# A change to a kernel

A Trainium2 kernel in raw Bass. Each change is traced through the code before it is run; then its result is given, and at the end why.

## The inputs

From the reference program:

~~~python
D_MODEL = 2048
BATCH = 1
SEQ = 256
DEPTH = 2
DEC_BATCH = 8
DEC_SEQ = 8
PAST_LEN = 2048
PAGE_SIZE = 128
N_META = 16
EPS = 1e-6
MLSTM_HEADS = 4
MLSTM_DV = D_MODEL // MLSTM_HEADS
MLSTM_DK = MLSTM_DV // 2
MLSTM_CHUNK = 64
QK_WIDTH = MLSTM_HEADS * MLSTM_DK
V_WIDTH = MLSTM_HEADS * MLSTM_DV
MLSTM_IN_WIDTH = 2 * QK_WIDTH + 2 * V_WIDTH + 2 * MLSTM_HEADS
POOL_WINDOWS = (2, 4, 8, 16)
POOL_GROUPS = len(POOL_WINDOWS)
POOL_GROUP_DIM = D_MODEL // POOL_GROUPS
POOL_PAD = max(POOL_WINDOWS) - 1
D_FF = (8 * D_MODEL // 3 + 127) // 128 * 128
CONV_WIDTH = 3
CONV_PAD = CONV_WIDTH - 1
N_MLSTM_LAYERS = (DEPTH + 1) // 2
N_POOL_LAYERS = DEPTH // 2
kernel_name = 'mlstm_pool_hybrid_decode_step'
~~~

The reference program's inputs, by name, type and shape:

~~~text
x_prompt: float32 [1, 256, 2048]
x_sample: float32 [8, 8, 2048]
state_mlstm_C: float32 [1, 8, 4, 256, 512]
state_mlstm_n: float32 [1, 8, 4, 256]
state_mlstm_m: float32 [1, 8, 4]
state_pool: float32 [1, 8, 15, 2048]
state_ffn_conv: float32 [2, 8, 2, 5504]
meta_tokens: float32 [16, 2048]
norm_mix: float32 [2, 2048]
norm_ffn: float32 [2, 2048]
norm_final: float32 [2048]
w_mlstm_in: float32 [1, 2048, 6152]
b_mlstm_gate: float32 [1, 8]
g_mlstm_out: float32 [1, 2048]
w_mlstm_out: float32 [1, 2048, 2048]
w_pool: float32 [1, 4, 512, 512]
pool_scale: float32 [1, 2048]
w_up: float32 [2, 2048, 11008]
conv_w: float32 [2, 3, 5504]
conv_b: float32 [2, 5504]
w_down: float32 [2, 5504, 2048]
~~~

## The kernel

This version passes the check below. Parts that the changes do not touch are left out, as marked.

~~~python
from contextlib import ExitStack
import concourse.bass as bass
from concourse import mybir
F32 = mybir.dt.float32
F32R = mybir.dt.float32r
ALU = mybir.AluOpType
ACT = mybir.ActivationFunctionType
P = 128
D = 2048
KT = D // P
META, SEQ = 16, 256
NP = META + SEQ
NB, NS = 8, 8
T = NP + NB * NS
H, DK, DV = 4, 256, 512
QK_W = H * DK
V_W = H * DV
EPS = 1e-6
F = 5504
FT = F // P
TOK = [(0, 128), (128, 128), (256, T - 256)]
TL = TOK[2][1]
PADW = 15
CW = 512
SLOTS = 4
TA = 3 * 128
STRIPS, PER = 4, 2
X0, X1, X2, XW = 0, NP, NP + NP - 128, NP + NP - 128 + 128
SPANS = [(0, P), (P - PADW, P), (2 * P - 2 * PADW, T - 2 * P + 2 * PADW)]
OUTS = [(META - 2, P), (P, 2 * P - PADW), (2 * P - PADW, T)]
# ... lines 31 to 36 stand in the diff
N_PASS = FT // PASS_T
C_PASS = 4 * (KT // 2) + 4 * (PASS_T // 2)
# ... lines 39 to 55 left out
        self.eng, self.sem, self.base, self.n = eng, sem, 0, 0
# ... lines 57 to 65 left out
def wait_apart(eng, passed, semaphore, value):
    eng.wait_ge(semaphore, value)
    eng.sem_inc(passed, 1)
def program(nc, I, O):
    with ExitStack() as ctx:
        def sb(name, shape, dt=F32):
            return ctx.enter_context(nc.sbuf_tensor(name, shape, dt))
        def sem(name):
            return ctx.enter_context(nc.semaphore(name))
        bank = [ctx.enter_context(nc.psum_tensor(f"bank{i}", [P, 512], F32)) for i in range(8)]
        SA, SB = bank[0:4], bank[4:8]
        YB = [SA[2], SA[3], SA[0], SA[1]] + SB
        x = sb("x", [P, KT, T])
        xh = sb("xh", [P, KT, T], F32R)
        xl = sb("xl", [P, KT, T], F32R)
# ... lines 81 to 85 left out
        ident = sb("ident", [P, P])
        ones = sb("ones", [P, P])
        mask = sb("mask", [P, XW])
        par = sb("par", [P, 7 * KT])
        cpar = sb("cpar", [P, 2, 4, FT])
        cp = sb("cp", [P, 4, PASS_T])
        rbc = sb("rbc", [P, T])
        eps = sb("eps", [P, 1])
        warm = sb("warm", [P, 1])
        warm_pool = sb("warm_pool", [P, 1])
        nT = sb("nT", [P, 2, NB, H])
        nP = sb("nP", [P, 2, H])
        mrows = sb("mrows", [32 + H, T])
        mtrow = sb("mtrow", [H, T])
        mrow, mm = mrows[0:H, :], mrows[32:32 + H, :]
        negeye = sb("negeye", [H, H])
        gcol = sb("gcol", [P, 3, 2, H])
        hcol = sb("hcol", [P, 3, 2])
        mb = sb("mb", [P, NB, H])
        mbh = sb("mbh", [P, NB])
# ... lines 106 to 112 stand in the diff
        area = sb("area", [P, AREA])
        def view(at, n, parts=P):
            assert at + n <= AREA
            return area[0:parts, at:at + n]
        at = 0
# ... lines 118 to 124 left out
        X = view(5184, XW)
        PS0 = view(5728, TA)
        PS1 = view(6112, 256)
        PS2 = view(6368, P)
# ... lines 129 to 133 left out
        WI = view(8550, NB * NS)
# ... lines 135 to 138 left out
        def owned(ap, n=32):
            return ap.rearrange("p (s c) -> p s c", c=n)[:, :, n - 16:]
        xtok = view(0, 3 * D).rearrange("p (s n) -> p s n", n=D)
        ptok = view(6144, P, 7 * KT)
# ... lines 143 to 150 stand in the diff
        Tt = view(1416, 4 * GW).rearrange("p (f t) -> p f t", t=GW)
        Sp = view(2832, 4 * T).rearrange("p (f t) -> p f t", t=T)
# ... lines 153 to 160 left out
        band, mixer, at = [], [], 9716
# ... lines 162 to 165 left out
        past = view(at, 4 * (OUTS[2][1] - OUTS[2][0]), NB * PADW).rearrange("p (w n) -> p w n", w=4)
        pbuf = view(13000, D, NB * PADW)
# ... lines 168 to 174 stand in the diff
        hi_done, lo_done, chunk_used = sem("hi_done"), sem("lo_done"), sem("chunk_used")
        evac = sem("accumulator_read")
        dve_step, pool_step = sem("dve_step"), sem("pool_step")
        in_par, in_gate = sem("in_par"), sem("in_gate")
# ... lines 179 to 185 stand in the diff
        wgg_ready, gates_mm = sem("wgg_ready"), sem("gates_mm")
        row_abs, row_exp, row_ln, rows_ready = sem("row_abs"), sem("row_exp"), sem("row_ln"), sem("rows_ready")
        gcol_mm, gcol_a, gcol_em = sem("gcol_mm"), sem("gcol_a"), sem("gcol_em")
        mrow_ready, mb_ready, mb_read = sem("mrow_ready"), sem("mb_ready"), sem("mb_read")
        x_exp, pm_ready, qm_ready = sem("x_exp"), sem("pm_ready"), sem("qm_ready")
        s_ready, kt_ready, ps_ready, ktok_ready = sem("s_ready"), sem("kt_ready"), sem("ps_ready"), sem("ktok_ready")
# ... lines 192 to 196 left out
        wsum_ready, ps_clear, cleared = sem("wsum_ready"), sem("ps_clear"), sem("cleared")
        sp_passed = sem("sp_passed")
        e_zero, cnew_ready, c_updated = sem("e_zero"), sem("cnew_ready"), sem("c_updated")
# ... lines 200 to 215 left out
        w_in = I["w_mlstm_in"][0].rearrange("(k p) n -> p k n", p=P)
# ... lines 217 to 221 left out
        def _(sp):
            def chunk(c, k, parts):
                s = k % SLOTS
                if not (isinstance(c, int) and c + k < SLOTS):
                    sp.wait_ge(lo_done, c + (k - SLOTS + 1))
                for to, src in parts:
                    sp.dma_start(to(w_raw[:, s]), src).then_inc(raw_landed[s], 16)
# ... lines 229 to 231 left out
            def one_row(w, k0, c0):
# ... lines 233 to 255 stand in the diff
                sp.dma_start(bg[32:32 + H, :], I["b_mlstm_gate"][0, H:2 * H].rearrange("(h a) -> h a", a=1)).then_inc(in_gate, 16)
# ... lines 257 to 262 stand in the diff
                        wait_apart(sp, sp_passed, kt_ready, h + 1)
                        wait_apart(sp, sp_passed, qm_ready, h + 1)
                    elif not isinstance(h, int):
                        sp.wait_ge(c_stored[b], 16 * h)
# ... lines 267 to 275 stand in the diff
                            if isinstance(h, int):
                                sp.wait_ge(gcol_mm, 1)
# ... lines 278 to 356 left out
        def _(pe):
# ... lines 358 to 362 left out
            def gemm(banks, c, k0, nkt, nt, xhi, xlo, c0, free=None, guard=None, fresh=None, amid=None):
                for i in range((nkt + 1) // 2):
# ... lines 365 to 370 left out
                    for t in range(nt):
                        if i == 0 and free:
                            free(t)
                        if i == 0 and guard and t in guard:
                            pe.wait_ge(*guard[t])
# ... lines 376 to 378 left out
                                                 kt == 0, kt == nkt - 1)
# ... lines 380 to 416 stand in the diff
            def new_states(h, e):
                def products(r):
                    i, k = r // 2, r % 2
                    if r == 0:
                        pe.wait_ge(evac, e)
                        pe.wait_ge(wkb_ready, h + 1)
                    else:
                        pe.wait_ge(c_updated, 16 * h + 4 * r)
                    for s in range(STRIPS):
                        own = slice(32 * s, 32 * s + 32)
                        pe.matmul(SB[s][:, :], wkb[own, i, k * P:(k + 1) * P], vtok[own, 2, :],
                                  start=True, stop=True).then_inc(cnew_ready, 1)
# ... lines 429 to 459 stand in the diff
                        for k in range(2):
                            m_ = pe.matmul(out, qk[:, 2 + k, s * P:(s + 1) * P], qk[:, k, t0:t1],
                                           start=(k == 0), stop=(k == 1))
                    m_.then_inc(s_ready, 1)
                    for k in range(2):
                        for s in range(3):
                            m_ = pe.transpose(SA[1 + k][:, s * P:(s + 1) * P], qk[:, 2 + k, s * P:(s + 1) * P], ident[:, :])
                    m_.then_inc(kt_ready, 1)
                def values():
                    pe.wait_ge(evac, e + 8)
# ... lines 470 to 509 left out
                def hidden():
                    pe.wait_ge(n_read, h + 1)
                    pe.wait_ge(hn_ready, 3 * h + 3)
                    for s, (t0, n) in enumerate(((0, P), (P, P), (2 * P, P))):
# ... lines 514 to 520 stand in the diff
                for k in range(2):
                    pe.wait_ge(wkp_ready, h + 1)
                    pe.wait_ge(evac, e + (8 + (1, 4)[k]))
# ... lines 524 to 527 left out
                guard = {2: (cst_ready, 2 * h + 1), 3: (cst_ready, 2 * h + 2)}
                for n in range(4):
                    gemm((SA, SB)[n % 2], c, 24 + 2 * n, 4, 4, hh, hl, 0,
                         free=after(e + 4 + 4 * n) if n >= 2 else None, guard=guard if n == 0 else None,
                         fresh=(lambda kt: pe.wait_ge(hl_ready, 4 * h + (kt + 2))) if n == 0 else None)
# ... lines 533 to 596 left out
            def pooling():
                turn(1)
# ... lines 599 to 605 stand in the diff
                    used = pe.matmul(out, squares[2][:, 3, cols], one, start=False, stop=False)
                    m_ = pe.matmul(out, sums[2][:, cols], one, start=False, stop=True)
                used.then_inc(st_squ, 2)
# ... lines 609 to 680 left out
        def _(act):
            def hi(c, k):
                s = k % SLOTS
                if isinstance(c, int) and c + k >= C_END:
                    return
                act.wait_ge(raw_landed[s], c * 8 + 32 * (k // SLOTS + 1))
                if not (isinstance(c, int) and c + k < SLOTS):
                    act.wait_ge(chunk_used, c + (k - SLOTS + 1))
                nc.scalar.activation(w_hi[:, s], w_raw[:, s], ACT.Copy).then_inc(hi_done, 1)
            def his(c, k0, k1):
                for k in range(k0, k1):
                    hi(c, k)
            def turned(i):
                n, s = i // 3, i % 3
                if i == 2:
                    act.wait_ge(tail_stored[0], 32 * (N_PASS + 1))
                    act.wait_ge(tail_stored[1], 32 * N_PASS)
                act.wait_ge(xt_mm, i + 1)
                nc.scalar.activation(XT[s][:, n * CW:(n + 1) * CW], SA[i % 4][0:SPANS[s][1], :], ACT.Copy).then_inc(xt_read[0], 1)
# ... lines 700 to 734 stand in the diff
                for b in range(i, NB, PER):
                    act.wait_ge(c_updated, 16 * h + 8 * (i + 1))
                    act.dma_start(O["C_sample"][0][b].rearrange("h (k p) v -> p (h k) v", p=P)[:, bass.ds(2 * h, 2), :],
# ... lines 738 to 755 stand in the diff
                                              SA[1 + k][:, 0:TA].rearrange("p (s n) -> p s n", n=P), ACT.Copy)
# ... lines 757 to 911 left out
        def _(dve):
            step = Chain(dve, dve_step)
            V = nc.vector
            def lo(c, k):
                s = k % SLOTS
                if isinstance(c, int) and c + k >= C_END:
                    return
                dve.wait_ge(hi_done, c + (k + 1))
                V.tensor_tensor(w_lo[:, s], w_raw[:, s], w_hi[:, s].bitcast(F32), ALU.subtract).then_inc(lo_done, 1)
            def los(c, k0, k1):
                for k in range(k0, k1):
                    lo(c, k)
            def x_low(stage, gain, c0, k0, k1):
                for kt in range(k0, k1):
                    dve.wait_ge(xh_done, stage * KT + kt + 1)
                    V.scalar_tensor_tensor(xl[:, kt, c0:], x[:, kt, c0:], par[:, gain * KT + kt:gain * KT + kt + 1],
                                           xh[:, kt, c0:].bitcast(F32), ALU.mult, ALU.subtract).then_inc(xl_done, 1)
            def inv_rms(k):
                dve.wait_ge(rt_ready, k)
                V.reciprocal(rbc[:, :], sums[k - 1]).then_inc(r_ready, 1)
                dve.wait_ge(r_ready, k)
# ... lines 933 to 965 stand in the diff
            step(V.tensor_tensor(row[8][h4], row[1][h4], row[7][h4], ALU.subtract))
            step(V.tensor_copy(row[4][h4], row[8][h4]))
# ... lines 968 to 970 left out
            step(V.tensor_tensor(mtrow[:, :], row[7][h4], mrow[:, :], ALU.add))
            for to, src in ((rpad[0], row[8][h4]), (rpad[1], mtrow[:, :])):
# ... lines 973 to 1006 stand in the diff
                    if t < 2:
                        V.scalar_tensor_tensor(qk[:, t, 0:NP], SA[t][:, 0:NP], DK ** -0.5, rbc[:, 0:NP], ALU.mult, ALU.mult)
                        V.scalar_tensor_tensor(owned(qk[:, t, 2 * P:]), owned(SA[t][:, NP:T], 16), DK ** -0.5,
                                               owned(rbc[:, NP:], 16), ALU.mult, ALU.mult).then_inc(evac, 1)
                    else:
                        V.tensor_tensor(qk[:, t, 0:NP], SA[t][:, 0:NP], rbc[:, 0:NP], ALU.mult)
# ... lines 1013 to 1018 stand in the diff
                def of(ap, i):
                    return ap[:, :, :].rearrange("p k (s c) -> p k s c", c=32)[:, :, :, META + NS * i:META + NS * i + NS]
# ... lines 1021 to 1026 left out
                step.sync()
                for i in range(PER):
# ... lines 1029 to 1035 stand in the diff
                    dve.wait_ge(ps_clear, h)
                V.tensor_tensor(PS0[:, 0:NP], SA[0][:, X0:X1], X[:, X0:X1], ALU.mult)
                V.tensor_tensor(PS1[:, 0:NP - P], SA[0][:, X1:X2], X[:, X1:X2], ALU.mult)
                V.tensor_tensor(PS2, SA[3][:, 0:P], X[:, X2:XW], ALU.mult).then_inc(ps_ready, 1)
                los(c, 14, 19)
                dve.wait_ge(chunk_used, c + 16)
                for t in range(4):
                    V.tensor_tensor(v[:, t, 0:NP], SB[t][:, 0:NP], rbc[:, 0:NP], ALU.mult)
                    V.tensor_tensor(owned(v[:, t, 2 * P:]), owned(SB[t][:, NP:T], 16), owned(rbc[:, NP:], 16),
                                    ALU.mult).then_inc(evac, 1)
# ... lines 1046 to 1086 left out
                for f in range(4):
                    dve.wait_ge(sig_done, 4 * h + (2, 3, 3, 4)[f])
                    V.scalar_tensor_tensor(hf[:, f, 0:NP], SB[f][:, 0:NP], gh[:, f:f + 1], o[:, f, 0:NP], ALU.mult, ALU.mult)
                    V.scalar_tensor_tensor(owned(hf[:, f, NP:], 16), owned(SB[f][:, 2 * P:TA]), gh[:, f:f + 1],
                                           owned(o[:, f, NP:], 16), ALU.mult, ALU.mult).then_inc(hf_ready, 1)
# ... lines 1092 to 1095 left out
                for n in range(4):
                    los(c, 28 + 2 * n, 30 + 2 * n)
                    dve.wait_ge(chunk_used, c + (26 + 2 * n))
# ... lines 1099 to 1104 stand in the diff
                    for s in range(STRIPS):
                        b = PER * s + i
                        dve.wait_ge(cnew_ready, 16 * h + (4 * r + s + 1))
                        V.scalar_tensor_tensor(Cr[b][:, k], Cr[b][:, k], WI[:, NS * b + NS - 1:NS * b + NS],
                                               SB[s][:, :], ALU.mult, ALU.add).then_inc(c_updated, 1)
# ... lines 1110 to 1169 left out
            def turned(i):
                n, s = i // 3, i % 3
                if i == 5:
                    dve.wait_ge(tail_stored[0], 32 * (N_PASS + 1))
                    dve.wait_ge(tail_stored[1], 32 * N_PASS)
                dve.wait_ge(xt_mm, i + 1)
                V.tensor_copy(XT[s][:, n * CW:(n + 1) * CW], SA[i % 4][0:SPANS[s][1], :]).then_inc(xt_read[1], 1)
# ... lines 1177 to 1237 left out
        def _(pool):
# ... lines 1239 to 1242 left out
            G.affine_select(out=ident[:, :], in_=ident[:, :], compare_op=ALU.not_equal, fill=1.0, base=0,
                            pattern=[[-1, P]], channel_multiplier=1).then_inc(consts, 1)
# ... lines 1245 to 1256 stand in the diff
            step(G.affine_select(out=negeye[:, :], in_=negeye[:, :], compare_op=ALU.not_equal, fill=-1.0, base=0,
# ... lines 1258 to 1264 left out
            for s in range(STRIPS):
                at = X2 + 32 * s
                own = mask[:, at + META:at + 32].rearrange("p (b s) -> p b s", s=NS)
                G.affine_select(out=own, in_=own, compare_op=ALU.is_ge, fill=0.0, base=-META - 32 * s,
                                pattern=[[-NS, PER], [0, NS]], channel_multiplier=1)
                if s:
# ... lines 1271 to 1291 stand in the diff
                pool.wait_ge(pm_ready, h + 1)
# ... lines 1293 to 1405 left out
def kernel(**inputs):
# ... lines 1407 to 1410 left out
    arrays, I, O = {}, {}, {}
# ... lines 1412 to 1414 left out
        I[name] = nc.dram_tensor(f"in_{name}", a.shape, mybir.dt.from_np(a.dtype), kind="ExternalInput").ap()
    for name, shape in OUTPUTS:
        O[name] = nc.dram_tensor(f"out_{name}", shape, F32, kind="ExternalOutput").ap()
# ... lines 1418 to 1420 left out
~~~

## The check

Each version is built for the chip and then run in the instruction-level simulator with its race detector on. The run must end, and the outputs must be finite and agree with the reference within bounds. A version can fail by a data race, a semaphore race, a deadlock, NaN or inf, wrong values, a read of memory that it has not written, or a refusal by the build. The simulator fills memory that was never written with NaN and refuses most reads of bytes that still belong to an earlier tile.

## Change 1, to the kernel above

~~~diff
--- before.py
+++ after.py
@@ -31,6 +31,7 @@
 WINDOWS = (2, 4, 8, 16)
 GW = 2 + NP + NB * (2 + NS)
 BIG = -1.0e38
+PIECES = (slice(0, D // 4), slice(D // 4, D // 2), slice(D // 2, D))
 C_HEAD = 3 * (KT // 2) + 4 * 2
 C_FFN0 = H * C_HEAD
 PASS_T = 8
@@ -106,7 +107,9 @@
         nh = sb("nh", [P, 2, NB])
         gh = sb("gh", [P, 4])
         bg = sb("bg", [36, 1])
-        rc = sb("rc", [P, 16])
+        parts = sb("parts", [P, 3, 3])
+        rtok = sb("rtok", [P, 3, 3])
+        pick = sb("pick", [P, 36])
         stat = sb("stat", [P, 8, 3])
         nt2 = sb("nt2", [P, 2, NB])
         AREA = 16550
@@ -143,8 +146,10 @@
         ctok = view(6272, 4 * P, 86).rearrange("p (s n) -> p s n", n=P)
         ntok = view(6784, DK, NB * H)
         wgr = view(8614, KT * 8).rearrange("p (k n) -> p k n", n=8)
-        wgg = view(8742, KT * 36).rearrange("p (k n) -> p k n", n=36)
-        sqr = view(9318, 4 * T).rearrange("p (s n) -> p s n", n=T)
+        wgg = view(8742, KT * 32).rearrange("p (k n) -> p k n", n=32)
+        spent = view(9318, D // 2)
+        rdiag = view(8038, 3 * P).rearrange("p (s n) -> p s n", n=P)
+        gsum = view(15670, T)
         row = [view(10662 + i * T, T, 36) for i in range(12)]
         rpad = [view(7528 + i * P, P, H) for i in range(2)]
         E = view(0, 4 * GW).rearrange("p (f t) -> p f t", t=GW)
@@ -168,7 +173,7 @@
         ytok = view(7668, 3 * D).rearrange("p (s n) -> p s n", n=D)
         nsto = view(5620, DK, NB * H)
         npst = view(5876, DK, H)
-        sums = [view(15670, T), view(14758, T)] + [view(15670, T)] * 3
+        sums = {k: view(14758 if k == 1 else 15670, T) for k in range(1, 5)}
         def seqs(ap, pad=0):
             return ap.rearrange("p (b s) -> p b s", s=NS + pad)[:, :, pad:]
         raw_landed = [sem(f"raw_landed{s}") for s in range(SLOTS)]
@@ -179,7 +184,9 @@
         in_x = [sem(f"in_x{s}") for s in range(3)]
         consts, warmed = sem("consts"), sem("warmed")
         pe_passed, pool_passed = sem("pe_passed"), sem("pool_passed")
-        st_tr, st_ev = sem("start_transposed"), sem("start_read")
+        st_tr, st_ev, st_eva = sem("start_transposed"), sem("start_read_vector"), sem("start_read_scalar")
+        in_tab, row_sq, row_sum, rdiag_ready = sem("in_tables"), sem("rows_squared"), sem("rows_summed"), sem("rdiag_ready")
+        rbc_mm, gates_read, gates_sum = sem("rbc_mm"), sem("gates_read"), sem("gates_sum")
         st_sq, st_squ = sem("square_ready"), sem("square_used")
         xh_done, xl_done = sem("xh_done"), sem("xl_done")
         ssq_ready, rms_mm, rt_ready, r_ready = sem("ssq_ready"), sem("rms_mm"), sem("rt_ready"), sem("r_ready")
@@ -233,23 +240,23 @@
                 return [(lambda r, j=j: r[:, 0, j * 256:j * 256 + 256],
                          w[:, bass.ds(k0, 1), bass.ds(c0 + j * 256, 256)].rearrange("p a n -> p (a n)"))
                         for j in range(2)]
-            sp.dma_start(xtok[0:META, 0, :], I["meta_tokens"]).then_inc(in_x[0], 16)
-            sp.dma_start(xtok[META:P, 0, :], I["x_prompt"][0, 0:P - META]).then_inc(in_x[0], 16)
-            sp.dma_start(xtok[:, 1, :], I["x_prompt"][0, P - META:2 * P - META]).then_inc(in_x[1], 16)
-            sp.dma_start(xtok[0:META, 2, :], I["x_prompt"][0, 2 * P - META:SEQ]).then_inc(in_x[2], 16)
-            sp.dma_start(xtok[META:TL, 2, :], I["x_sample"].rearrange("b s d -> (b s) d")).then_inc(in_x[2], 16)
-            at = 0
-            for a in (I["norm_mix"], I["norm_ffn"], I["norm_final"].rearrange("(a n) -> a n", a=1), I["g_mlstm_out"],
-                      I["pool_scale"]):
-                n = a.shape[0] * KT
-                sp.dma_start(ptok[at:at + n, :], a.rearrange("a (k p) -> (a k) p", p=P)).then_inc(in_par, 16)
-                at += n
-            for i in range(2):
-                sp.dma_start(ctok[:, 2 * i, :], I["conv_w"][i, 0:2].rearrange("j (k p) -> (j k) p", p=P)).then_inc(in_par, 16)
-                sp.dma_start(ctok[0:FT, 2 * i + 1, :], I["conv_w"][i, 2].rearrange("(k p) -> k p", p=P)).then_inc(in_par, 16)
-                sp.dma_start(ctok[FT:2 * FT, 2 * i + 1, :],
-                             I["conv_b"][i].rearrange("(k p) -> k p", p=P)).then_inc(in_par, 16)
-            sp.dma_start(ntok, I["state_mlstm_n"][0].rearrange("b h k -> (b h) k")).then_inc(in_par, 16)
+            def x_piece(p):
+                cols = PIECES[p]
+                for rows, s, src in ((slice(0, META), 0, I["meta_tokens"]), (slice(META, P), 0, I["x_prompt"][0, 0:P - META]),
+                                     (slice(0, P), 1, I["x_prompt"][0, P - META:2 * P - META]),
+                                     (slice(0, META), 2, I["x_prompt"][0, 2 * P - META:SEQ]),
+                                     (slice(META, TL), 2, I["x_sample"].rearrange("b s d -> (b s) d"))):
+                    sp.dma_start(xtok[rows, s, cols], src[:, cols]).then_inc(in_x[p], 16)
+            def qk_chunk(c, h, k):
+                chunk(c, k, [(lambda r, j=j: r[:, :, j * DK:(j + 1) * DK],
+                              w_in[:, 2 * k:2 * k + 2, bass.ds(j * QK_W + h * DK, DK)]) for j in range(2)])
+            x_piece(0)
+            qk_chunk(0, 0, 0)
+            qk_chunk(0, 0, 1)
+            x_piece(1)
+            qk_chunk(0, 0, 2)
+            qk_chunk(0, 0, 3)
+            x_piece(2)
             sp.dma_start(wgr, w_in[:, :, 2 * QK_W + 2 * V_W:]).then_inc(in_gate, 16)
             with nc.allow_non_contiguous_dma(reason="40 gate biases and stabilisers"):
                 sp.dma_start(bg[0:H, :], I["b_mlstm_gate"][0, 0:H].rearrange("(h a) -> h a", a=1)).then_inc(in_gate, 16)
@@ -257,6 +264,12 @@
                 sp.dma_start(row[11][0:H, 0:NB], I["state_mlstm_m"][0].rearrange("b h -> h b")).then_inc(in_gate, 16)
             sp.dma_start(mb[:, :, :].rearrange("p b h -> p (b h)"),
                          I["state_mlstm_m"].rearrange("a b h -> a (b h)").to_broadcast([P, NB * H])).then_inc(in_gate, 16)
+            for i in range(2):
+                sp.dma_start(ctok[:, 2 * i, :], I["conv_w"][i, 0:2].rearrange("j (k p) -> (j k) p", p=P)).then_inc(in_tab, 16)
+                sp.dma_start(ctok[0:FT, 2 * i + 1, :], I["conv_w"][i, 2].rearrange("(k p) -> k p", p=P)).then_inc(in_tab, 16)
+                sp.dma_start(ctok[FT:2 * FT, 2 * i + 1, :],
+                             I["conv_b"][i].rearrange("(k p) -> k p", p=P)).then_inc(in_tab, 16)
+            sp.dma_start(ntok, I["state_mlstm_n"][0].rearrange("b h k -> (b h) k")).then_inc(in_tab, 16)
             def c_loads(h, batch):
                 for b in batch:
                     if b == 0:
@@ -267,9 +280,8 @@
                     src = I["state_mlstm_C"][0, b].rearrange("h (k p) v -> p (h k) v", p=P)
                     sp.dma_start(Cr[b], src[:, bass.ds(2 * h, 2), :]).then_inc(c_landed[b], 16)
             def head(h, c):
-                for k in range(KT // 2):
-                    chunk(c, k, [(lambda r, j=j: r[:, :, j * DK:(j + 1) * DK],
-                                  w_in[:, 2 * k:2 * k + 2, bass.ds(j * QK_W + h * DK, DK)]) for j in range(2)])
+                for k in range(SLOTS if isinstance(h, int) else 0, KT // 2):
+                    qk_chunk(c, h, k)
                 for blk in range(2):
                     for k in range(KT // 2):
                         if (blk, k) == (0, 6):
@@ -380,37 +392,55 @@
                     mm_.then_inc(chunk_used, 1)
             def after(e):
                 return lambda t: pe.wait_ge(evac, e + (t + 1))
-            pe.wait_ge(consts, 1)
-            for s, (t0, n) in enumerate(TOK):
-                pe.wait_ge(in_x[s], 16 * (2, 1, 2)[s])
-                for q in range(4):
-                    if s == 2:
-                        pe.wait_ge(st_ev, q + 1)
+            def turned(n):
+                if n % 3 < 2:
+                    pe.wait_ge(st_ev, 2 + 2 * (n // 3) + n % 3)
+                else:
+                    pe.wait_ge(st_eva, n // 3 + 1)
+            def to_features(q):
+                pe.wait_ge(in_x[min(q, 2)], 16 * 5)
+                for s, (t0, m) in enumerate(TOK):
+                    n = 3 * q + s
+                    if n == 3:
+                        pe.wait_ge(st_ev, 1)
+                    elif n > 3:
+                        turned(n - 4)
                     for t in range(4):
                         kt = 4 * q + t
-                        m_ = pe.transpose(bank[(4 * s + q) % 8][:, t * P:t * P + n], xtok[0:n, s, kt * P:(kt + 1) * P],
-                                          ident[0:n, 0:n])
+                        m_ = pe.transpose(SB[n % 4][:, t * P:t * P + m], xtok[0:m, s, kt * P:(kt + 1) * P], ident[0:m, 0:m])
                     m_.then_inc(st_tr, 1)
-            pe.wait_ge(in_par, 16 * 12)
-            pe.wait_ge(st_ev, 8)
-            pe.transpose(SB[0][:, 0:7 * KT], ptok, ident[0:7 * KT, 0:7 * KT]).then_inc(st_tr, 1)
-            for i in range(2):
-                for s in range(2):
-                    m_ = pe.transpose(SB[1 + i][:, s * 2 * FT:(s + 1) * 2 * FT], ctok[:, 2 * i + s, :],
-                                      ident[0:2 * FT, 0:2 * FT])
+            def gates():
+                turned(9)
+                turned(10)
+                turned(11)
+                pe.wait_ge(wgg_ready, 1)
+                for k in range(KT // 4):
+                    for s in range(4):
+                        kt = 4 * k + s
+                        m_ = pe.matmul(SB[3][32 * s:32 * s + 32, 0:T], wgg[:, kt, :], x[:, kt, :], start=(k == 0),
+                                       stop=(k == KT // 4 - 1), skip_group_check=True)
+                m_.then_inc(gates_mm, 1)
+            def row_scales():
+                pe.wait_ge(rdiag_ready, 1)
+                for s, (t0, n) in enumerate(TOK):
+                    m_ = pe.matmul(SB[0][:, t0:t0 + n], ones[0:n, :], rdiag[0:n, s, 0:n], start=True, stop=True)
+                m_.then_inc(rbc_mm, 1)
+                pe.wait_ge(gates_read, 1)
+                pe.matmul(SB[1][0:36, 0:T], pick[:, :], gsum, start=True, stop=True).then_inc(gates_sum, 1)
+            def parameters():
+                pe.wait_ge(in_tab, 16 * 7)
+                for i in range(2):
+                    for s in range(2):
+                        at = (2 * i + s) * 2 * FT
+                        m_ = pe.transpose(SB[2][:, at:at + 2 * FT], ctok[:, 2 * i + s, :], ident[0:2 * FT, 0:2 * FT])
                 m_.then_inc(st_tr, 1)
-            for k in range(2):
-                m_ = pe.transpose(SB[3][:, k * 32:(k + 1) * 32], ntok[:, k * P:(k + 1) * P], ident[0:32, 0:32])
-            m_.then_inc(st_tr, 1)
-            pe.wait_ge(st_ev, 16)
-            pe.wait_ge(wgg_ready, 1)
-            for kt in range(KT):
-                m_ = pe.matmul(SB[0][0:36, 0:T], wgg[:, kt, :], x[:, kt, :], start=(kt == 0), stop=(kt == KT - 1))
-            m_.then_inc(gates_mm, 1)
-            for kt in range(KT):
-                pe.wait_ge(st_sq, kt + 1)
-                m_ = pe.matmul(SB[1][:, 0:T], ones[:, :], sqr[:, kt % 4, :], start=(kt == 0), stop=(kt == KT - 1))
-                m_.then_inc(st_squ, 1)
+                for k in range(2):
+                    m_ = pe.transpose(SB[3][:, k * 32:(k + 1) * 32], ntok[:, k * P:(k + 1) * P], ident[0:32, 0:32])
+                m_.then_inc(st_tr, 1)
+            pe.wait_ge(consts, 1)
+            pe.wait_ge(in_par, 16 * 5)
+            pe.transpose(SB[3][:, 0:7 * KT], ptok, ident[0:7 * KT, 0:7 * KT]).then_inc(st_tr, 1)
+            to_features(0)
             def sum_squares(out, k):
                 pe.wait_ge(ssq_ready, k)
                 pe.matmul(out, ones[:, :], sums[k], start=True, stop=True).then_inc(rms_mm, 1)
@@ -429,31 +459,35 @@
                 return {at: (lambda r=r: products(r)) for r, at in enumerate((1, 2, 4, 5))}
             def head(h, c, e):
                 first = isinstance(h, int)
-                pe.wait_ge(xl_done, KT)
-                def stabilisers():
+                def columns():
+                    pe.wait_ge(rows_ready, 1)
+                    pe.wait_ge(evac, e + 4)
+                    for s in range(3):
+                        cols = slice(s * P, s * P + P) if s < 2 else slice(0, P)
+                        at = s * 8
+                        pe.transpose(SA[1][:, at:at + 4], row[8][0:H, cols] if s < 2 else rpad[0], ident[0:H, 0:H])
+                        m_ = pe.transpose(SA[1][:, at + 4:at + 8], mtrow[:, cols] if s < 2 else rpad[1], ident[0:H, 0:H])
+                    m_.then_inc(gcol_mm, 1)
+                    stabilisers(SA[3])
+                def stabilisers(out):
+                    pe.wait_ge(mrow_ready, h + 1)
+                    pe.matmul(out[:, 0:T], ones[32:32 + H, :], mm[:, :], start=True, stop=True).then_inc(mb_ready, 1)
+                def next_stabilisers():
+                    pe.wait_ge(c_updated, 16 * h)
+                    stabilisers(SB[3])
+                if first:
+                    gemm(SA, c, 0, KT, 4, xh, xl, 0, fresh=lambda kt: pe.wait_ge(xl_done, kt + 2),
+                         amid={1: lambda: to_features(1), 2: lambda: to_features(2), 3: lambda: to_features(3), 4: gates,
+                               5: row_scales, 6: parameters})
+                    guard = {0: (r_ready, 1), 1: (rows_ready, 1), 2: (st_ev, 10), 3: (st_ev, 11)}
+                else:
+                    gemm(SA, c, 0, KT, 4, xh, xl, 0, free=after(e - 8), amid={**new_states(h - 1, e), 7: next_stabilisers})
+                    guard = {t: (c_updated, 16 * h) for t in range(3)}
+                    guard[3] = (mb_read, h + 1)
+                def scores():
                     if first:
-                        pe.wait_ge(rows_ready, 1)
-                        for s in range(3):
-                            cols = slice(s * P, s * P + P) if s < 2 else slice(0, P)
-                            pe.transpose(SB[2][:, s * 8:s * 8 + 4], row[8][0:H, cols] if s < 2 else rpad[0], ident[0:H, 0:H])
-                            m_ = pe.transpose(SB[2][:, s * 8 + 4:s * 8 + 8], mtrow[:, cols] if s < 2 else rpad[1],
-                                              ident[0:H, 0:H])
-                        m_.then_inc(gcol_mm, 1)
-                    else:
-                        pe.wait_ge(c_updated, 16 * h)
-                    pe.wait_ge(mrow_ready, h + 1)
-                    pe.matmul(SB[3][:, 0:T], ones[32:32 + H, :], mm[:, :], start=True, stop=True).then_inc(mb_ready, 1)
-                gemm(SA, c, 0, KT, 4, xh, xl, 0, free=None if first else after(e - 8),
-                     amid={5: stabilisers} if first else {**new_states(h - 1, e), 7: stabilisers})
-                guard = {3: (mb_read, h + 1)}
-                if not first:
-                    for t in range(3):
-                        guard[t] = (c_updated, 16 * h)
-                if first:
-                    guard[0] = (rows_ready, 1)
-                    guard[1] = (r_ready, 1)
-                    guard[2] = (gcol_em, 1)
-                def scores():
+                        pe.wait_ge(gcol_a, 1)
+                        pe.wait_ge(mb_read, 1)
                     pe.wait_ge(evac, e + 4)
                     for s, (out, t0, t1) in enumerate(((SA[0][:, X0:X1], 0, NP), (SA[0][:, X1:X2], P, NP),
                                                        (SA[3][:, 0:P], 2 * P, TA))):
@@ -514,7 +548,8 @@
                         for f in range(4):
                             m_ = pe.transpose(SB[f][:, t0:t0 + n], hn[:, s, f * P:(f + 1) * P], ident[:, :])
                     m_.then_inc(ht_ready, 1)
-                gemm(SB, c, 8, KT, 4, xh, xl, 0, free=None if first else after(e - 4), guard=guard, amid={2: scores})
+                gemm(SB, c, 8, KT, 4, xh, xl, 0, free=None if first else after(e - 4), guard=guard,
+                     amid={1: columns, 4: scores} if first else {2: scores})
                 gemm(SA, c, 16, KT, 4, xh, xl, 0,
                      guard={0: (ps_ready, h + 1), 1: (ktok_ready, h + 1)},
                      amid={1: values, 3: own_numerators, 4: past_numerators, 7: hidden})
@@ -599,7 +634,7 @@
                 turn(2)
                 pe.wait_ge(evac, E_POOL)
                 pe.wait_ge(ssq_ready, 2)
-                pe.wait_ge(st_sq, 3 * KT)
+                pe.wait_ge(st_sq, 2 * KT)
                 for s, (c0, m) in enumerate(SPANS):
                     out, cols, one = SB[3][0:m, s:s + 1], slice(c0, c0 + m), ones[:, 0:1]
                     pe.matmul(out, squares[2][:, 2, cols], one, start=True, stop=False)
@@ -700,35 +735,78 @@
             def hand_over(stage, n):
                 e = (0, E_FFN0, E_POOL, E_FFN1, E_END)[stage] - 16
                 gain = (0, 2, 1, 3, 4)[stage] * KT
+                sq = (stage - 1) * KT
                 for kt in range(4 * n, 4 * n + 4):
                     act.wait_ge(evac, e + kt + 1)
                     if stage in (1, 3):
                         c0 = G0[stage // 2]
                         nc.scalar.activation(xh[:, kt, c0:], x[:, kt, c0:], ACT.Copy,
                                              scale=par[:, gain + kt:gain + kt + 1]).then_inc(xh_done, 1)
-                    act.wait_ge(st_squ, stage * KT + kt - 3)
+                    if sq + kt > 3:
+                        act.wait_ge(st_squ, sq + kt - 3)
                     nc.scalar.activation(squares[stage][:, kt % 4], x[:, kt], ACT.Square).then_inc(st_sq, 1)
                 for kt in range(4 * n, 4 * n + 4):
                     g = par[:, gain + kt:gain + kt + 1]
                     if stage == 4:
-                        act.wait_ge(st_sq, stage * KT + kt + 1)
+                        act.wait_ge(st_sq, sq + kt + 1)
                         nc.scalar.activation(x[:, kt, META:], x[:, kt, META:], ACT.Copy, scale=g).then_inc(y_ready, 1)
             def rms(ps, k):
                 act.wait_ge(rms_mm, k)
                 nc.scalar.activation(sums[k], ps[:, 0:T], ACT.Sqrt, bias=eps[:, :], scale=1.0 / D).then_inc(rt_ready, 1)
             def sqrt_table():
                 nc.scalar.activation(warm[:, :], eps[:, :], ACT.Sqrt).then_inc(warmed, 1)
-            his(0, 0, SLOTS)
-            act.wait_ge(st_ev, 13)
-            for kt in range(KT):
-                nc.scalar.activation(xh[:, kt], x[:, kt], ACT.Copy, scale=par[:, kt:kt + 1]).then_inc(xh_done, 1)
-                if kt >= 4:
-                    act.wait_ge(st_squ, kt - 3)
-                nc.scalar.activation(sqr[:, kt % 4], x[:, kt], ACT.Square).then_inc(st_sq, 1)
-            act.wait_ge(st_squ, KT)
-            nc.scalar.activation(sums[0], SB[1][:, 0:T], ACT.Sqrt, bias=eps[:, :], scale=1.0 / D).then_inc(rt_ready, 1)
+            def gather(q):
+                act.wait_ge(st_tr, 1 + 3 * q + 3)
+                nc.scalar.activation(x[:, 4 * q:4 * q + 4, TOK[2][0]:T],
+                                     SB[(3 * q + 2) % 4][:, :].rearrange("p (f t) -> p f t", t=P)[:, :, 0:TL],
+                                     ACT.Copy).then_inc(st_eva, 1)
+            def x_high(q):
+                act.wait_ge(st_ev, 3 + 2 * q)
+                act.wait_ge(st_eva, q + 1)
+                for kt in range(4 * q, 4 * q + 4):
+                    nc.scalar.activation(xh[:, kt], x[:, kt], ACT.Copy, scale=par[:, kt:kt + 1]).then_inc(xh_done, 1)
+            def row_squares(p):
+                act.wait_ge(in_x[p], 16 * 5)
+                cols = PIECES[p]
+                for s, (t0, n) in enumerate(TOK):
+                    if p + s:
+                        act.wait_ge(row_sq, 3 * p + s)
+                    nc.scalar.activation(spent[0:n, 0:cols.stop - cols.start], xtok[0:n, s, cols], ACT.Square,
+                                         accum_out=parts[0:n, s, p:p + 1]).then_inc(row_sq, 1)
+            at = 0
+            for a in (I["norm_mix"], I["norm_ffn"], I["norm_final"].rearrange("(a n) -> a n", a=1), I["g_mlstm_out"],
+                      I["pool_scale"]):
+                n = a.shape[0] * KT
+                act.dma_start(ptok[at:at + n, :], a.rearrange("a (k p) -> (a k) p", p=P)).then_inc(in_par, 16)
+                at += n
+            hi(0, 0)
+            gather(0)
+            x_high(0)
+            hi(0, 1)
+            act.wait_ge(consts, 2)
+            row_squares(0)
+            hi(0, 2)
+            gather(1)
+            x_high(1)
+            hi(0, 3)
+            row_squares(1)
+            hi(0, 4)
+            gather(2)
+            x_high(2)
+            row_squares(2)
+            hi(0, 5)
+            gather(3)
+            x_high(3)
+            hi(0, 6)
+            act.wait_ge(row_sum, 1)
+            nc.scalar.activation(rtok[:, 1], rtok[:, 0], ACT.Sqrt, bias=eps[:, :], scale=1.0 / D).then_inc(rt_ready, 1)
+            hi(0, 7)
+            act.wait_ge(gates_mm, 1)
+            nc.scalar.activation(gsum, SB[3][:, 0:T], ACT.Copy).then_inc(gates_read, 1)
+            hi(0, 8)
             act.wait_ge(row_abs, 1)
             nc.scalar.activation(row[5][0:H], row[4][0:H], ACT.Exp).then_inc(row_exp, 1)
+            hi(0, 9)
             act.wait_ge(row_exp, 1)
             nc.scalar.activation(row[6][0:H], row[5][0:H], ACT.Ln, bias=ones[0:H, 0:1]).then_inc(row_ln, 1)
             def c_stores(h, i):
@@ -738,18 +816,20 @@
                                  Cr[b]).then_inc(c_stored[b], 16)
             def head(h, c, e):
                 first = isinstance(h, int) and h == 0
-                his(c, 4, 9)
                 if not first:
+                    his(c, 4, 9)
                     c_stores(h - 1, 0)
                     his(c, 9, 11)
                     c_stores(h - 1, 1)
-                if first:
+                else:
+                    his(c, 10, 12)
                     act.wait_ge(gcol_a, 1)
                     nc.scalar.activation(gcol[:, :, 1], gcol[:, :, 1], ACT.Exp, scale=-1.0).then_inc(gcol_em, 1)
+                    hi(c, 12)
                 act.wait_ge(mb_read, h + 1)
                 nc.scalar.activation(X, X, ACT.Exp)
                 nc.scalar.activation(WI, WI, ACT.Exp).then_inc(x_exp, 1)
-                his(c, 9 if first else 11, 14)
+                his(c, 13 if first else 11, 14)
                 act.wait_ge(kt_ready, h + 1)
                 for k in range(2):
                     m_ = nc.scalar.activation(ktok[:, :, k * P:(k + 1) * P],
@@ -933,33 +1013,52 @@
             def add_to_x(banks, n, c0):
                 for t in range(4):
                     V.tensor_tensor(x[:, 4 * n + t, c0:], banks[t][:, c0:T], x[:, 4 * n + t, c0:], ALU.add).then_inc(evac, 1)
-            for s, (t0, n) in enumerate(TOK):
-                for q in range(4):
-                    dve.wait_ge(st_tr, 4 * s + q + 1)
-                    V.tensor_copy(x[:, 4 * q:4 * q + 4, t0:t0 + n],
-                                  bank[(4 * s + q) % 8][:, :].rearrange("p (f t) -> p f t", t=P)[:, :, 0:n]).then_inc(st_ev, 1)
-            dve.wait_ge(st_tr, 13)
-            V.tensor_copy(par[:, :], SB[0][:, 0:7 * KT]).then_inc(st_ev, 1)
-            for i in range(2):
-                dve.wait_ge(st_tr, 14 + i)
-                V.tensor_copy(cpar[:, i].rearrange("p a f -> p (a f)"), SB[1 + i][:, 0:4 * FT]).then_inc(st_ev, 1)
-            dve.wait_ge(st_tr, 16)
-            V.tensor_copy(nT[:, :, :, :].rearrange("p k b h -> p (k b h)"), SB[3][:, 0:64]).then_inc(st_ev, 1)
+            def gather(q):
+                for s in range(2):
+                    dve.wait_ge(st_tr, 1 + 3 * q + s + 1)
+                    V.tensor_copy(x[:, 4 * q:4 * q + 4, s * P:s * P + P],
+                                  SB[(3 * q + s) % 4][:, :].rearrange("p (f t) -> p f t", t=P)).then_inc(st_ev, 1)
+            dve.wait_ge(st_tr, 1)
+            V.tensor_copy(par[:, :], SB[3][:, 0:7 * KT]).then_inc(st_ev, 1)
+            gather(0)
+            lo(0, 0)
+            x_low(0, 0, 0, 0, 2)
+            lo(0, 1)
+            x_low(0, 0, 0, 2, 4)
+            gather(1)
+            lo(0, 2)
+            x_low(0, 0, 0, 4, 8)
+            lo(0, 3)
+            gather(2)
+            x_low(0, 0, 0, 8, 12)
+            lo(0, 4)
             dve.wait_ge(in_gate, 16 * 5)
             dve.wait_ge(consts, 2)
-            dve.wait_ge(st_ev, 13)
-            gain = par[:, 0:KT].unsqueeze(2).to_broadcast([P, KT, 4])
-            V.tensor_tensor(wgg[:, :, 0:4], wgr[:, :, 0:4], gain, ALU.mult)
-            V.tensor_tensor(wgg[:, :, 32:36], wgr[:, :, 4:8], gain, ALU.mult).then_inc(wgg_ready, 1)
-            los(0, 0, SLOTS)
-            x_low(0, 0, 0, 0, KT)
-            inv_rms(1)
-            dve.wait_ge(gates_mm, 1)
+            dve.wait_ge(st_ev, 1)
+            V.tensor_tensor(wgg[:, :, 0:8], wgr, par[:, 0:KT].unsqueeze(2).to_broadcast([P, KT, 8]), ALU.mult).then_inc(wgg_ready, 1)
+            dve.wait_ge(row_sq, 9)
+            step(V.tensor_tensor(rtok[:, 2], parts[:, :, 0], parts[:, :, 1], ALU.add))
+            V.tensor_tensor(rtok[:, 0], rtok[:, 2], parts[:, :, 2], ALU.add).then_inc(row_sum, 1)
+            lo(0, 5)
+            gather(3)
+            x_low(0, 0, 0, 12, 16)
+            lo(0, 6)
+            dve.wait_ge(rt_ready, 1)
+            step(V.reciprocal(rtok[:, 2], rtok[:, 1]))
+            for s in range(3):
+                m_ = V.tensor_scalar(rdiag[:, s], ident[:, :], rtok[:, 2, s:s + 1], None, ALU.mult)
+            m_.then_inc(rdiag_ready, 1)
+            lo(0, 7)
+            dve.wait_ge(rbc_mm, 1)
+            V.tensor_copy(rbc[:, :], SB[0][:, 0:T]).then_inc(r_ready, 1)
+            dve.wait_ge(r_ready, 1)
+            dve.wait_ge(gates_sum, 1)
             h4 = slice(0, H)
-            step(V.tensor_tensor(row[0], SB[0][0:36, 0:T], rbc[0:36, :], ALU.mult))
+            step(V.tensor_tensor(row[0], SB[1][0:36, 0:T], rbc[0:36, :], ALU.mult))
             V.tensor_scalar(row[1][h4], row[0][h4], bg[0:H, :], None, ALU.add)
             step(V.tensor_scalar(row[2][h4], row[0][32:36], bg[32:36, :], None, ALU.add))
             V.scalar_tensor_tensor(row[4][h4], row[2][h4], -1.0, row[2][h4], ALU.mult, ALU.min).then_inc(row_abs, 1)
+            lo(0, 8)
             dve.wait_ge(row_ln, 1)
             step(V.scalar_tensor_tensor(row[3][h4], row[2][h4], 0.0, row[6][h4], ALU.min, ALU.subtract))
             step(V.tensor_tensor_scan(row[7][h4], row[9][h4], row[3][h4], 0.0, ALU.mult, ALU.add))
@@ -973,34 +1072,22 @@
                 V.tensor_copy(to[:, 0:META], src[:, 2 * P:NP])
                 m_ = V.tensor_copy(owned(to), owned(src[:, NP:], 16))
             m_.then_inc(rows_ready, 1)
+            dve.wait_ge(st_tr, 14)
+            V.tensor_copy(cpar[:, :].rearrange("p i a f -> p (i a f)"), SB[2][:, 0:8 * FT]).then_inc(st_ev, 1)
+            dve.wait_ge(st_tr, 15)
+            V.tensor_copy(nT[:, :, :, :].rearrange("p k b h -> p (k b h)"), SB[3][:, 0:64]).then_inc(st_ev, 1)
             def head(h, c, e):
                 first = isinstance(h, int) and h == 0
                 if not first:
                     dve.wait_ge(mb_ready, h)
                 V.tensor_scalar(mm[:, :], mrow[:, :], negeye[:, bass.ds(h, 1)], None, ALU.mult).then_inc(mrow_ready, 1)
-                if first:
-                    los(c, 4, 9)
-                    dve.wait_ge(gcol_mm, 1)
-                    V.tensor_copy(gcol[:, :].rearrange("p s a h -> p (s a h)"), SB[2][:, 0:24]).then_inc(gcol_a, 1)
-                    dve.wait_ge(gcol_em, 1)
-                else:
+                if not first:
                     update(h - 1, c, 0)
-                V.tensor_copy(hcol[:, :, :].unsqueeze(3), gcol[:, :, :, bass.ds(h, 1)])
-                V.tensor_copy(mbh[:, :].unsqueeze(2), mb[:, :, bass.ds(h, 1)])
-                V.tensor_copy(nh[:, :, :].unsqueeze(3), nT[:, :, :, bass.ds(h, 1)])
-                step(V.tensor_copy(gh[:, :], par[:, bass.ds(5 * KT + 4 * h, 4)]))
+                    scales(h, SB[3])
+                los(c, 9, 11)
                 if first:
                     dve.wait_ge(cleared, 1)
-                dve.wait_ge(mb_ready, h + 1)
-                nM = SB[3]
-                V.tensor_scalar(X[:, X0:X1], nM[:, 0:NP], hcol[:, 0, 0:1], 0.0, ALU.add, ALU.min)
-                V.tensor_scalar(X[:, X1:X2], nM[:, P:NP], hcol[:, 1, 0:1], 0.0, ALU.add, ALU.min)
-                V.tensor_scalar(X[:, X2:X2 + META], nM[:, 2 * P:NP], hcol[:, 2, 0:1], 0.0, ALU.add, ALU.min)
-                V.tensor_scalar(owned(X[:, X2:XW]), owned(nM[:, NP:T], 16), hcol[:, 2, 0:1], 0.0, ALU.add, ALU.min)
-                V.tensor_tensor(seqs(WI), seqs(nM[:, NP:T]), mbh[:, :].unsqueeze(2).to_broadcast([P, NB, NS]),
-                                ALU.add).then_inc(mb_read, 1)
-                los(c, 9, 11)
-                if not first:
+                else:
                     dve.wait_ge(c_stored[0], 16 * h)
                 dve.wait_ge(chunk_used, c + 8)
                 for t in range(4):
@@ -1013,6 +1100,12 @@
                         V.tensor_tensor(owned(qk[:, t, 2 * P:]), owned(SA[t][:, NP:T], 16), owned(rbc[:, NP:], 16),
                                         ALU.mult).then_inc(evac, 1)
                 lo(c, 11)
+                if first:
+                    dve.wait_ge(gcol_mm, 1)
+                    V.tensor_copy(gcol[:, :].rearrange("p s a h -> p (s a h)"), SA[1][:, 0:24]).then_inc(gcol_a, 1)
+                    lo(c, 12)
+                    dve.wait_ge(gcol_em, 1)
+                    scales(h, SA[3])
                 dve.wait_ge(x_exp, h + 1)
                 V.tensor_tensor(X, X, mask[:, :], ALU.mult).then_inc(pm_ready, 1)
                 dve.wait_ge(evac, e + 2)
@@ -1029,7 +1122,7 @@
                     m_ = V.tensor_tensor(of(qn, i), qmi(i),
                                          nh[:, :, i::PER].unsqueeze(3).to_broadcast([P, 2, STRIPS, NS]), ALU.mult)
                 m_.then_inc(qm_ready, 1)
-                los(c, 12, 14)
+                los(c, 13 if first else 12, 14)
                 dve.wait_ge(s_ready, h + 1)
                 dve.wait_ge(pm_ready, h + 1)
                 if not first:
@@ -1099,6 +1192,18 @@
                     add_to_x((SA, SB)[n % 2], n, 0)
                     if isinstance(h, int) and h == H - 1:
                         x_low(1, 2, G0[0], 4 * n, 4 * n + 4)
+            def scales(h, nM):
+                V.tensor_copy(hcol[:, :, :].unsqueeze(3), gcol[:, :, :, bass.ds(h, 1)])
+                V.tensor_copy(mbh[:, :].unsqueeze(2), mb[:, :, bass.ds(h, 1)])
+                V.tensor_copy(nh[:, :, :].unsqueeze(3), nT[:, :, :, bass.ds(h, 1)])
+                step(V.tensor_copy(gh[:, :], par[:, bass.ds(5 * KT + 4 * h, 4)]))
+                dve.wait_ge(mb_ready, h + 1)
+                V.tensor_scalar(X[:, X0:X1], nM[:, 0:NP], hcol[:, 0, 0:1], 0.0, ALU.add, ALU.min)
+                V.tensor_scalar(X[:, X1:X2], nM[:, P:NP], hcol[:, 1, 0:1], 0.0, ALU.add, ALU.min)
+                V.tensor_scalar(X[:, X2:X2 + META], nM[:, 2 * P:NP], hcol[:, 2, 0:1], 0.0, ALU.add, ALU.min)
+                V.tensor_scalar(owned(X[:, X2:XW]), owned(nM[:, NP:T], 16), hcol[:, 2, 0:1], 0.0, ALU.add, ALU.min)
+                V.tensor_tensor(seqs(WI), seqs(nM[:, NP:T]), mbh[:, :].unsqueeze(2).to_broadcast([P, NB, NS]),
+                                ALU.add).then_inc(mb_read, 1)
             def update(h, c, k0):
                 for r in range(4):
                     i, k = r // 2, r % 2
@@ -1245,12 +1350,17 @@
             G.memset(eps[:, :], EPS)
             G.memset(stat[:, :, :], 1.0)
             G.memset(gcol[:, :, :, :], 0.0)
+            G.memset(parts[:, :, :], 1.0)
+            G.memset(pick[:, :], 0.0)
             G.memset(row[9][0:H], 1.0)
             G.memset(row[10][0:H], 0.0)
             G.memset(negeye[:, :], 0.0)
-            for t in range(16):
-                G.memset(rc[:, t:t + 1], 1.0 / (t + 1))
             step(G.memset(wgg, 0.0))
+            wait_apart(pool, pool_passed, consts, 1)
+            for s in range(4):
+                own = slice(32 * s, 32 * s + 2 * H)
+                G.tensor_copy(pick[own, 0:H], ident[own, 32 * s:32 * s + H])
+                G.tensor_copy(pick[own, 32:32 + H], ident[own, 32 * s + H:32 * s + 2 * H])
             for s, value in ((9, 0.0), (10, BIG)):
                 G.memset(row[s][0:H, 0:1], value)
                 G.memset(row[s][0:H, NP:T:NS], value)
@@ -1271,21 +1381,23 @@
                     G.memset(mask[:, at:at + META], 0.0)
             G.memset(area[0:H, 7528:7784], 0.0)
             G.memset(area[:, 14758:15526], 0.0).then_inc(consts, 1)
-            pool.wait_ge(st_tr, 16)
+            pool.wait_ge(st_tr, 14)
+            pool.wait_ge(row_sq, 9)
             G.memset(area[:, 5184:6496], 0.0)
-            G.memset(area[:, 0:3072], 0.0).then_inc(cleared, 1)
+            holes = area[:, 0:8 * TA].rearrange("p (f t) -> p f t", t=TA)[:, :, 2 * P + 32:TA]
+            G.memset(holes.rearrange("p f (s c) -> p f s c", c=32)[:, :, :, 0:META], 0.0).then_inc(cleared, 1)
             def sum_of_squares(k):
                 if k > 1:
                     pool.wait_ge(r_ready, k)
                 for kt in range(14 if k == 2 else KT):
-                    pool.wait_ge(st_sq, k * KT + kt + 1)
+                    pool.wait_ge(st_sq, (k - 1) * KT + kt + 1)
                     if kt:
-                        pool.wait_ge(st_squ, k * KT + kt)
+                        pool.wait_ge(st_squ, (k - 1) * KT + kt)
                         m_ = G.tensor_tensor(sums[k], sums[k], squares[k][:, kt % 4], ALU.add)
                     else:
                         m_ = G.tensor_copy(sums[k], squares[k][:, 0])
                     m_.then_inc(st_squ, 1)
-                pool.wait_ge(st_squ, k * KT + kt + 1)
+                pool.wait_ge(st_squ, (k - 1) * KT + kt + 1)
                 pool.sem_inc(ssq_ready, 1)
             def head(h):
                 first = isinstance(h, int)
~~~

### Trace

1. The hunks in order.
 - Constants: `PIECES` (columns 0:512, 512:1024, 1024:2048).
 - Buffers: `rc` goes; `parts`, `rtok`, `pick` come. `wgg` narrows to 32 columns; `spent`, `rdiag`, `gsum` replace `sqr`; `sums` becomes a dict over 1..4.
 - Semaphores: `st_eva`, `in_tab`, `row_sq`, `row_sum`, `rdiag_ready`, `rbc_mm`, `gates_read`, `gates_sum`.
 - SP: x arrives by pieces, mixed with chunks 0..3; tables move to `in_tab`; `head` starts at chunk 4.
 - PE: start-up moves into `amid` of the first gemm (SB banks); gates go to four quadrants of SB[3]; `columns` and the first stabilisers go to SA[1], SA[3]; `scores` moves to 4.
 - PE pooling, ACT `hand_over`, Pool sums: `st_sq`/`st_squ` lose one stage.
 - ACT: parameter DMAs, gathers, row squares, gate copy. DVE: gathers, `rdiag`, `scales` split out. Pool: `parts`, `pick`, smaller clear.

2. Input counts. `x_piece` issues five DMAs, and PE and ACT wait `16 * 5` on each `in_x[p]`. `ptok` gets five DMAs of 32+32+16+16+16 = 112 rows = 7*KT; PE waits `16 * 5`. `in_tab` gets 2*3+1 = 7 and PE waits `16 * 7`. `in_gate` still gets 5. These are full totals, as the Trainium skill's DMA page demands of a completion semaphore.

3. Bank rotation in `to_features`. Tile n = 3q+s uses SB[n % 4]; parameters sit in SB[3] first. `st_tr` is 1 after them, then 1+n+1 per tile, 13 at the end. DVE waits `1 + 3*q + s + 1`, ACT `1 + 3*q + 3`: equal. `st_ev` is 1 for `par`, then 2+2q+s; `turned(n)` waits exactly that, or `st_eva` q+1. Trips: n=3 waits `st_ev` 1 (SB[3]); n=4 waits 2 (reader of n=0); n=6 waits `st_eva` 1 (n=2); n=11 waits `st_ev` 7 (n=7, q=2, s=1). Every reuse is behind its reader.

4. Does `gates` read x too early? `turned(9..11)` is `st_ev` 8, 9 and `st_eva` 4, so all x and all SB tiles are read out. Each of four quadrants gets `start` at k=0 and k=1..3 accumulate. The PSUM page clears bits per bank and written quadrant, and 32 columns at partition 32s fill one quadrant, so four open groups do not clear each other. The remaining doubt is unwritten PSUM in the full 128-partition read: `wgg` columns 8..31 are zeroed by Pool, so all 128 rows by 336 columns are written.

5. Does `pick` sum the right rows? Row 32s+j goes to column j, row 32s+4+j to column 32+j; `wgg[:, :, 0:8]` holds input gates then forget gates, matching the old 0:4 and 32:36. Columns 4..31 are zero, so `row[0]` is finite. `ident` is awaited by `wait_apart(... consts, 1)`, and `step(G.memset(wgg...))` follows the memset of `pick`. PE reads `pick` after `wgg_ready`, which DVE posts after `consts` 2.

6. Row scales. `parts` is 1.0 everywhere first, and ACT waits `consts` 2 before writing. `row_sq` reaches 9; the scratch `spent` is rewritten behind `row_sq` 3p+s. For TL = 80, rows 80..127 stay 1+1+1, finite. The chain `row_sum`, `rt_ready`, `step(V.reciprocal...)`, `rdiag_ready` orders every `rtok` slot. `ones[0:n].T @ rdiag[0:n, s, 0:n]` broadcasts the reciprocals to all partitions over 128+128+80 = 336 columns. SB[0] last held n=8, read at `st_eva` 3, already covered by 4.

7. SB[3] is reused by `ntok` in `parameters`. PE waited `gates_read` in `row_scales`, after the ACT copy. SB[2] held n=10, read; four 86-column pieces give 344 = 8*FT, in the order of `p (i a f)`. The gemm of chunk 8 guards SB[0] by `r_ready`, SB[1] by `rows_ready`, SB[2] by `st_ev` 10 and SB[3] by 11: 1+8+2 = 11. Each matches its bank's last reader.

8. Can the start deadlock? `amid` is invoked in left-out lines; the chunk increment is the last line of the loop body, so it runs ahead of chunk i's matmuls. `hi(k)` waits `chunk_used` k-3.
 - Chunk 0 needs `xl_done` 2 and `lo` 0: supplied by `hi(0,0)`, `gather(0)`, `x_high(0)`.
 - `to_features(2)`, before chunk 2, needs `st_ev` 4, 5, given by `gather(1)`. `to_features(3)` needs 6, 7: DVE's `gather(2)` comes after `lo(0,3)`, and ACT issues `hi(0,3)` after `x_high(1)`.
 - `hi(0,7)` needs four chunks used; chunk 3 precedes `gates`. `hi(0,8)` needs chunk 4, after `gates`, whose inputs come earlier on DVE and ACT.
 - `hi(0,9)` needs chunk 5, which follows `row_scales`; that needs `rdiag_ready` and `gates_read`, both issued before. `row_ln` then comes and DVE has already passed `lo(0,8)`.
 No cycle. A doubt: `fresh` with `kt + 2` would want 17 if called at kt 15. The other use, `4 * h + (kt + 2)` with four increments a head, permits only even kt, so 16 is the maximum.

9. First-head middle. PE `columns` before chunk 9 needs `rows_ready`, `evac` 4, `mrow_ready` 1. DVE increments `mrow_ready`, does `los(c, 9, 11)`, waits `cleared` and eight used chunks, then gives `evac` 4. ACT's `his(c, 10, 12)` needs 7 and 8 used chunks. After `gcol_mm` come `gcol_a`, `lo(c,12)` (`hi(12)` wants nine used, chunk 8 done), `gcol_em`, `scales`. `scores` comes before chunk 12, and SP blocks on `kt_ready` only before chunk 14. Progress holds.

10. SA reuse. SA[1] and SA[3] are written in `columns` after `evac` 4, their q/k readers. `scores` overwrites them after `gcol_a` 1 and `mb_read` 1, both tested when `first`. `nT`, written just before the head, is read by `scales` after `gcol_mm`, behind PE's `st_ev` 11 guard; the bare DVE drain is not relied on. For later heads `next_stabilisers` keeps `c_updated`, and guard 3 keeps `mb_read`.

11. Is the smaller clear enough? `holes` takes columns 288..383 of each 384-wide row, first 16 of every 32. The writes to `qk` and `v` cover 0..271 and 16..31 of each strip from 256, so just 288..303, 320..335 and 352..367 remain, and these are cleared. The view lines for `qk` and `v` are left out; eight rows of 384 give the old 3072 columns. Pool waits `st_tr` 14 (ctok read) and `row_sq` 9, so the xtok readers are done. `ntok` starts at 6784, past 6496.

12. Area overlaps: `wgg` ends 9254, `spent` 9318..10342, rows start at 10662, `rdiag` 8038..8422 sits between `rpad` (to 7784) and `WI` (8550), `gsum` 15670..16006. They are disjoint. C loads wait `kt_ready`, later than all these readers. The rows of `parts`, `rtok` and `pick`, less that of `rc`, add 152 bytes a partition.

13. Square counts. Stage 1 now starts at 0; `hand_over`, Pool and pooling (`2 * KT`) all shift by one KT. Stage 2 has 14 from Pool plus 2 from PE. `inv_rms(k)` for k = 2 and 4 reads `sums[1]` and `sums[3]`; `rt_ready` 1 still comes from the start. Left-out lines might name `rc`, `sqr` or an old count; nothing printed shows that.

14. Weighing: no printed line yields a fault. The riskiest new access is the reuse of SA[1] and SA[3] for columns and stabilisers inside the second gemm; it is closed by `pe.wait_ge(evac, e + 4)` before and by `pe.wait_ge(gcol_a, 1)` with `pe.wait_ge(mb_read, 1)` after. The forecast is a pass, with residual doubt for left-out users of renumbered semaphores.

Verdict before the run: it passes the check (chance of passing: 83 in 100).

### Result

The version passed the check. It also gave the right result on a Trainium2 chip.

## Why change 1 passed

A near version failed with a data race:

~~~text
RaceCondition: Single-core race (core 0)
READ(area) without proper synchronization with prior op WRITE(area) which is Pool instruction #45, but this READ is only synchronized with Pool instructions through #43.
Prior Instruction I-16760 :  PL Memset out=[dt.float32@area_set+288:[[16550, 128], [384, 8], [32, 3], [1, 16]]] mode=Const constant=0  update:S[cleared]++1
Current Instruction I-2914 :  PE Matmult out=[dt.float32@bank2_set+384:[[512, 128], [1, 128]]] in=[dt.float32@area_set+256:[[16550, 128], [1, 128]], dt.float32@area_set+1024:[[16550, 128], [1, 128]]] start_tensor_calc=True stop_tensor_calc=False tile_size=(128, 128) tile_position=(0, 0) 
~~~

From that version to this one (the hunks that bear on the fault; 4 others are left out):

~~~diff
--- before.py
+++ after.py
@@ -486,7 +486,10 @@
                     guard[3] = (mb_read, h + 1)
                 def scores():
+                    if first:
+                        pe.wait_ge(gcol_a, 1)
+                        pe.wait_ge(mb_read, 1)
                     pe.wait_ge(evac, e + 4)
                     for s, (out, t0, t1) in enumerate(((SA[0][:, X0:X1], 0, NP), (SA[0][:, X1:X2], P, NP),
-                                                       (SA[2][:, TA:TA + P], 2 * P, TA))):
+                                                       (SA[3][:, 0:P], 2 * P, TA))):
                         for k in range(2):
                             m_ = pe.matmul(out, qk[:, 2 + k, s * P:(s + 1) * P], qk[:, k, t0:t1],
@@ -1082,5 +1086,7 @@
                     scales(h, SB[3])
                 los(c, 9, 11)
-                if not first:
+                if first:
+                    dve.wait_ge(cleared, 1)
+                else:
                     dve.wait_ge(c_stored[0], 16 * h)
                 dve.wait_ge(chunk_used, c + 8)
@@ -1097,8 +1103,7 @@
                 if first:
                     dve.wait_ge(gcol_mm, 1)
-                    V.tensor_copy(gcol[:, :].rearrange("p s a h -> p (s a h)"), SA[1][:, TA:TA + 24]).then_inc(gcol_a, 1)
+                    V.tensor_copy(gcol[:, :].rearrange("p s a h -> p (s a h)"), SA[1][:, 0:24]).then_inc(gcol_a, 1)
                     lo(c, 12)
                     dve.wait_ge(gcol_em, 1)
-                    dve.wait_ge(cleared, 1)
                     scales(h, SA[3])
                 dve.wait_ge(x_exp, h + 1)
~~~

The place where it could most easily break is Pool's clear of the holes in `qk`. DVE writes the live strips and PE's `scores` reads whole 128-column blocks, holes included. PE does not wait on `cleared` in any printed line; it waits on `pe.wait_ge(evac, e + 4)`.

In this version DVE runs `dve.wait_ge(cleared, 1)` before the `qk` writes that raise `evac`, so PE's wait also orders the clear. Its new wait on `mb_read`, raised in `scales`, comes after `cleared` too.

The near version waited on `cleared` only after those four `evac` increments, just before `scales`, and its `scores` waited on `evac` alone. PE could then read while Pool was clearing.

The message names that pair. The memset starts at area+288, 8 rows of stride 384, 3 strips of 16. The matmul reads area+256 and area+1024, 128 columns each. With rows of 384 these are `qk` rows 0 and 2 at column 256, the s=2, k=0 product. The reads cover 256 to 383 and 1024 to 1151; the holes start at 288 and 1056.

The deciding rule comes from the message and the skill's overview: engines are ordered only by semaphores.

The trace in hindsight. The forecast was right. Step 9 came closest to deciding it: DVE "waits `cleared` and eight used chunks, then gives `evac` 4". It used this only for progress. Step 11 checked which columns are cleared and that Pool waits for the old readers, but not who reads the holes after the clear. Step 14 named the bank reuse in SA[1] and SA[3] as the riskiest; its waits are sound, and `mb_read` also orders the clear. Step 12 overstates one wait: in `c_loads` only `b == 0` is printed waiting on `kt_ready` (and `qm_ready`). For the first head, the wait printed after the `(0, 6)` test is `sp.wait_ge(gcol_mm, 1)`. So step 9's `kt_ready` block before chunk 14 is not shown either. PE raises `gcol_mm` only after `rows_ready`, which is also later than the readers of `wgg`, `rdiag` and `gsum` and ACT's writes of `spent`, so the conclusion of step 12 about them stands. Steps 8 and 11 rested on left-out lines: where `amid` is called, and the `qk` view. The pass settles for the simulator the doubts about deadlock and the renumbered semaphores; the message's offsets fit rows of 384.

To carry over. When a clear is narrowed to gaps between written strips and start-up work is reordered, find the first reader of the whole block and check that the semaphore it waits on is raised only after the clear is awaited.
